# Modulated transformer layer with softmax attention, gated linear attention and gated MLP

A Trainium2 kernel in Tile, and a series of changes to it. Each change is traced through the code, then its result is given.

The kernel computes one layer for 256 tokens of width 2048, splitting operands into a `hi` part and a `lo` remainder so that TensorE accumulates three products per block in PSUM banks. Weights arrive by `load` on the sync queue, ScalarE and VectorE split them into "whi" and "wlo" tiles, and `proj_nat`, `proj_T` and `proj_pair` walk the row blocks two at a time. Each pair of row blocks calls `tick`, which runs deferred work, steps a generator in `beside` such as `gla_A` or `attend`, and paces background steps. Tiles share slots by tag, and semaphores follow the reads and writes in the order in which the code issues them. `add_manual_dep` places side work among the products, and `in_order` fixes the engine orders of the opening.

## The inputs

The reference program's inputs, by name, type and shape:

~~~text
x: float32 [1, 256, 2048]
c: float32 [1, 2048]
ctx: float32 [1, 256, 2048]
c_ctx: float32 [2048]
w_mod: float32 [1, 2048, 12288]
b_mod: float32 [1, 12288]
g_mix: float32 [1, 2048]
w_in: float32 [1, 2048, 13344]
q_norm: float32 [1, 128]
k_norm: float32 [1, 128]
attn_sink: float32 [1, 16]
w_gate_f: float32 [1, 16, 1024]
b_gate_f: float32 [1, 1024]
w_gate_b: float32 [1, 16, 1024]
b_gate_b: float32 [1, 1024]
gla_norm: float32 [1, 512]
w_attn_o: float32 [1, 2048, 2048]
w_gla_o: float32 [1, 2048, 2048]
w_out: float32 [1, 2048, 2048]
g_ffn: float32 [1, 2048]
w_up: float32 [1, 2048, 11264]
conv_w: float32 [1, 3, 11264]
conv_b: float32 [1, 11264]
w_down: float32 [1, 5632, 2048]
~~~

## The kernel

This version passes the check below. Parts that the changes do not touch are left out, as marked.

~~~python
from contextlib import ExitStack
import numpy as np
import concourse.bass as bass
import concourse.tile as tile
from concourse import mybir
F32 = mybir.dt.float32
F32R = mybir.dt.float32r
U8 = mybir.dt.uint8
AF = mybir.ActivationFunctionType
ALU = mybir.AluOpType
AX = mybir.AxisListType
PSUM = bass.MemoryType.PSUM
P = 128
D = 2048
T = 256
KT = D // P
HD = 128
GRID_W = 64
EPS = 1e-6
NEG = -3.0e38
ORDERED = (mybir.EngineType.PE, mybir.EngineType.DVE, mybir.EngineType.Activation)
QA, KA, VA, QB, KB, VB, RB = 0, 2048, 2560, 3072, 4096, 5120, 7168
LR, GA, GB = 9216, 9248, 11296
LEAD = 4
NCOL = 128 + 4 * 88 + 16
WARM = (1, 8, 4, 3, 8)
MODB = [(t, 1) for t in range(4)] + [(t, 2) for t in range(4, 16, 2)]
DFF = 5632
SCALE = HD ** -0.5
class Placed:
    def __init__(self, engine, place):
        self.engine, self.place = engine, place
    def __getattr__(self, name):
        f = getattr(self.engine, name)
        def call(*a, **k):
            return self.place(f(*a, **k))
        return call
def layer_kernel(ctx, tc, A, out):
    nc = tc.nc
    V, S, G, PE = nc.vector, nc.scalar, nc.gpsimd, nc.tensor
    pool = lambda *a, **k: ctx.enter_context(tc.tile_pool(*a, **k))
# ... lines 42 to 53 left out
    def M(name, shape, dt=F32):
        return big.tile(shape, dt, name=name, tag="M")
    def W2(tag, name, shape, dt=F32):
        return f2.tile(shape, dt, name=name, tag=tag, bufs=F2_BUFS[tag])
    def bank(name, shape=(P, 512), side=False):
        return ps.tile(list(shape), F32, name=name, tag="side" if side else "main", bufs=3 if side else 1)
    def split(hi, lo, src):
        S.activation(hi, src, AF.Copy)
        V.tensor_tensor(lo, src, hi.bitcast(F32), op=ALU.subtract)
    last, pin = [None], [None]
    def mm(*a, **k):
        last[0] = PE.matmul(*a, **k).ins
    def after(i):
        if pin[0] is not None:
            tc.add_manual_dep(i.ins, pin[0].name, mybir.DependencyInfo(
                mybir.DependencyClass.NoSync, mybir.DependencyReason.DATA), reason="place among the products")
        return i
    V = Placed(V, after)
    S = Placed(S, after)
    def mm_b(*a, **k):
        return after(PE.matmul(*a, **k))
    def turn_b(*a):
        return after(PE.transpose(*a))
    def here():
        return len(nc.cur_bb.bb.instructions)
    def in_order(start):
        before = {}
        for i in nc.cur_bb.bb.instructions[start:]:
            if i.engine in ORDERED:
                if i.engine in before:
                    tc.add_manual_dep(i, before[i.engine].name, mybir.DependencyInfo(
                        mybir.DependencyClass.NoSync, mybir.DependencyReason.DATA), reason="order of the program")
                before[i.engine] = i
    chain, gate = [None], []
    def load(dst, src):
        d = nc.sync.dma_start(dst, src).ins
        for g in gate:
            tc.add_manual_dep(d, g.name, mybir.DependencyInfo(
# ... lines 92 to 94 left out
        elif chain:
            tc.add_manual_dep(d, chain[-1].name, mybir.DependencyInfo(
# ... lines 97 to 100 left out
    cT = sm.tile([P, KT, 2], F32, name="cT", tag="t128", bufs=2)
    nc.scalar.dma_start(cT, A["k_cT"])
    sel = cst.tile([P, 34], F32, name="sel")
    nc.scalar.dma_start(sel, A["k_sel"])
    cols = cst.tile([P, NCOL], F32, name="cols")
    nc.scalar.dma_start(cols[:, 0:112], A["k_cols"][:, 0:112])
    ident = cst.tile([P, P], F32, name="ident")
    lmask = cst.tile([P, 7, P], U8, name="lmask")
    sink = cst.tile([P, 16], F32, name="sink")
    ones = cst.tile([P, P], F32, name="ones")
    cS = W2("fb", "cS", [P, KT, 32])
    ccol = cst.tile([P, KT], F32, name="ccol")
# ... lines 113 to 115 left out
    bsc1 = cst.tile([P, KT], F32, name="bsc1")
    bg_steps = []
    bg_rate = [0.0, 0.0]
    beside = []
    later = []
    count = [0]
    def defer(n, fn):
        later.append([n, fn])
    def flush():
        while later:
            later.pop(0)[1]()
    def tick():
        pin[0] = last[0]
        count[0] += 1
        for e in later:
            e[0] -= 1
        due = [e for e in later if e[0] < 0]
        later[:] = [e for e in later if e[0] >= 0]
        for e in due:
            e[1]()
        if beside:
            beside[2] += beside[1]
            while beside[2] >= 1.0:
                beside[2] -= 1.0
                next(beside[0], None)
        pace()
        pin[0] = None
    def pace():
        bg_rate[1] += bg_rate[0]
        while bg_rate[1] >= 1.0 and bg_steps:
            bg_rate[1] -= 1.0
            bg_steps.pop(0)()
    opening = [True]
    def wload(src):
        n = src.shape[0] // P
        raw = wr.tile([P, 2, 512], F32, name="raw", tag="raw")
        load(raw[:, 0:n, :], src.rearrange("(c p) d -> p c d", p=P))
        return raw
    def wsplit(src, raw=None):
        raw = raw or wload(src)
        with tc.high_priority():
            hi = wh.tile([P, 2, 512], F32R, name="whi", tag="whi")
            lo = wh.tile([P, 2, 512], F32R, name="wlo", tag="wlo")
            n = src.shape[0] // P
            split(hi[:, 0:n, :], lo[:, 0:n, :], raw[:, 0:n, :])
        return hi, lo
    def proj_nat(w, r0, c0, kts, lhs, evac, get=wsplit, spare=0, banks=None):
        go = banks is None
        if go:
            banks = [bank("acm") if spare < 0 and i == 0 else bank("acx", side=True) if i < spare else
                     acc.tile([P, 512], F32, name="acc", tag="acc") for i in range(len(lhs))]
        for k0 in kts[::2]:
            tick()
            nk = min(2, kts[-1] + 1 - k0)
            hi, lo = get(w[r0 + k0 * P:r0 + (k0 + nk) * P, c0:c0 + 512])
            for i, l in enumerate(lhs):
                for k in range(nk):
                    kt = k0 + k
                    ahi, alo = l(kt)
                    mm(banks[i], ahi, hi[:, k, :], start=(go and kt == kts[0]), stop=False)
                    mm(banks[i], alo, hi[:, k, :], start=False, stop=False)
            if opening[0]:
                pace()
            for i, l in enumerate(lhs):
                for k in range(nk):
                    kt = k0 + k
                    mm(banks[i], l(kt)[0], lo[:, k, :], start=False, stop=(evac is not None and kt == kts[-1]))
        if evac is None:
            return banks
        for i in range(len(lhs)):
            evac(i, banks[i])
    def proj_T(w, c0, kts, rhs, evac, get=wsplit, banks=None, spare=(), fs=range(4)):
        n = len(rhs)
        per = 2 // n
        go = banks is None
        if go:
            banks = [bank("acx", side=True) if i in spare else acc.tile([P, 512], F32, name="acc", tag="acc")
                     for i in range(len(fs) // per)]
        for k0 in kts[::2]:
            tick()
            nk = min(2, kts[-1] + 1 - k0)
            hi, lo = get(w[k0 * P:(k0 + nk) * P, c0:c0 + 512])
            for part in range(2):
                if part and opening[0]:
                    pace()
                for f in fs:
                    for k in range(nk):
                        kt = k0 + k
                        w_ = (lo if part else hi)[:, k, f * P:(f + 1) * P]
                        for i, r in enumerate(rhs):
                            b = (f % per) if n == 1 else i
                            o = banks[f // per][:, b * T:(b + 1) * T]
                            ahi, alo = r(kt)
                            mm(o, w_, ahi, start=(go and kt == kts[0] and b == 0 and part == 0),
                                      stop=(evac is not None and kt == kts[-1] and part == 1), skip_group_check=True)
                            if part == 0:
                                mm(o, w_, alo, start=False, stop=False, skip_group_check=True)
        if evac is None:
            return banks
        for i in range(len(banks)):
            evac(i, banks[i])
    def proj_pair(w, c0, kts, pair, banks, evac):
        for k0 in kts[::2]:
            tick()
            nk = min(2, kts[-1] + 1 - k0)
            hi, lo = wsplit(w[k0 * P:(k0 + nk) * P, c0:c0 + 512])
            for f in range(4):
                for k in range(nk):
                    mm(banks[f], hi[:, k, f * P:(f + 1) * P], pair(k0 + k),
                              start=(k0 + k == kts[0]), stop=False, skip_group_check=True)
            for f in range(4):
                for k in range(nk):
                    mm(banks[f][:, 0:T], lo[:, k, f * P:(f + 1) * P], pair(k0 + k)[:, 0, :],
                              start=False, stop=(k0 + k == kts[-1]), skip_group_check=True)
        for f in range(4):
            evac(f, banks[f])
    ALL = list(range(KT))
    def mod_both(b):
        t0, n = MODB[b]
        w = 2 * n * P
        nk = 2048 // w
        src = A[f"k_wm{b}"]
        raws, a, tr = [], [], []
        def get(i):
            raw = M("mraw", [P, nk, w])
            load(raw, src[i].rearrange("p (k w) -> p k w", k=nk))
            raws.append(raw)
        def step(i):
            if i == 0:
                a.append(bank(f"pm{b}", (P, w), side=True))
            for k in range(nk):
                kt = i * nk + k
                q = 32 * (kt % 4)
                PE.matmul(a[0][q:q + 32, :], cS[:, kt, :], raws[i][:, k, :], start=(kt < 4), stop=(kt >= 12))
            if i == 16 // nk - 1:
                copy()
        def copy():
            tr.append(W2("fb", "mtr", [P, w]))
            S.activation(tr[0], a[0], AF.Copy)
        def fold():
            pc = bank(f"pcol{b}", (P, 2, n, 2))
            for part in range(2):
                for j in range(n):
                    PE.matmul(pc[:, part, j, :], tr[0][:, (part * n + j) * P:(part * n + j + 1) * P], sel[:, 0:2],
                              start=True, stop=True)
            for part, dst, add in ((0, shift1, bmod), (1, scale1, bsc1)):
                V.tensor_tensor(dst[:, :, t0:t0 + n], pc[:, part].rearrange("p n s -> p s n"),
                                add[:, t0:t0 + n].unsqueeze(1).to_broadcast([P, 2, n]), op=ALU.add)
            d = scale1[:, :, t0:t0 + n]
            V.tensor_tensor(d, d, gmix[:, t0:t0 + n].unsqueeze(1).to_broadcast([P, 2, n]), op=ALU.mult)
        n_ = 16 // nk
        return [lambda i=i: get(i) for i in range(n_)], [lambda i=i: step(i) for i in range(n_)] + [fold]
    pcl_side = [True]
    def matvec(parts, put=lambda fn: defer(3, fn)):
        seq = [(part, j, k0) for part in parts for j in range(part[4]) for k0 in range(0, KT, 2)]
        raws, a = {}, []
        def get(i):
            if i < len(seq) and i not in raws:
                (w, c0, _, _, _, _), j, k0 = seq[i]
                raws[i] = wload(w[k0 * P:k0 * P + 256, c0 + j * 512:c0 + (j + 1) * 512])
        def step(i):
# ... lines 277 to 289 left out
            if k0 == KT - 2:
                tr = W2("mod", "mtr", [P, 16, 32])
                V.transpose(tr.rearrange("p a c -> p (a c)"), a[0])
                rs = sm.tile([P, 16], F32, name="mrs", tag="mrs", bufs=2)
# ... lines 294 to 305 left out
    def rows_from_cols(name, col):
        pt = bank("pt_" + name, (KT, P), side=True)
        turn_b(pt, col, ident)
        row = sm.tile([KT, P], F32, name="row", tag="t128", bufs=2)
        S.activation(row, pt, AF.Copy)
        d = dram.tile([KT, P], F32, name="d" + name)
        G.dma_start(d, row)
        r = M(name, [P, D])
        G.dma_start(r, d.rearrange("k p -> (k p)").partition_broadcast(P))
        return r
    shift1 = cst.tile([P, 2, KT], F32, name="shift1")
    scale1 = cst.tile([P, 2, KT], F32, name="scale1")
    shift2 = cst.tile([P, KT], F32, name="shift2")
    scale2 = cst.tile([P, KT], F32, name="scale2")
    gcol1 = cst.tile([P, KT], F32, name="gcol1")
    gcol2 = cst.tile([P, KT], F32, name="gcol2")
    s2w = cst.tile([P, 4], F32, name="s2w")
    def rms_scale(ss, n, shape):
        v = sm.tile(shape, F32, name="msq", tag="msq")
        r = sm.tile(shape, F32, name="rstd", tag="rstd")
        t = sm.tile(shape, F32, name="newt", tag="newt")
# ... lines 327 to 334 left out
    def token_rows(tag, name, cols):
        pr = bank("pr", (P, T), side=True)
        for t in range(2):
            dg = sm.tile([P, P], F32, name="dg", tag="t128", bufs=2)
            V.tensor_scalar(dg, ident, cols[:, t:t + 1], None, op0=ALU.mult)
            PE.matmul(pr[:, t * P:(t + 1) * P], ones[:, 0:P], dg, start=True, stop=True)
        r = W2(tag, name, [P, T])
        S.activation(r, pr, AF.Copy)
        return r
    groups = MODB
    xr, rrow1 = [], []
    def load_tokens(s):
        for h in range(2):
            xr.append(M(f"xr{s}{h}", [P, 8, T]))
            for q in (0, 4):
                load(xr[-1][:, q:q + 4, :], A["k_cxT" if s else "k_xT"][h, :, q:q + 4, :])
    def token_sum(s, q, to):
        x_ = xr[2 * s + q // 2][:, 4 * (q % 2):4 * (q % 2) + 4, :]
        sq = wr.tile([P, 4, T], F32, name="sq4", tag="raw")
        S.activation(sq, x_, AF.Square)
        V.tensor_tensor(sq[:, 0:2, :], sq[:, 0:2, :], sq[:, 2:4, :], op=ALU.add)
        for k in range(2):
            PE.matmul(to[:, s, :], ones[:, 0:P], sq[:, k, :], start=(s == 0 and q == 0 and k == 0),
                      stop=(q == 3 and k == 1), skip_group_check=True)
        warm(WARM[0])
    cold = []
    def warm(n):
        if not cold:
            cold.append(acc.tile([P, 512], F32, name="warm", tag="acc"))
        for _ in range(n):
            PE.matmul(cold[0][:, 0:P], ones[:, 0:P], ones[:, 0:P], start=True, stop=True)
    def token_factors(ps_):
        vt = wr.tile([P, 2, 2 * T], F32, name="vt", tag="raw")
# ... lines 368 to 378 left out
    def h_tok(s, t):
        return lambda kt: (hh[s][kt // 8][:, kt % 8, t * P:(t + 1) * P],
                           hl[s][kt // 8][:, kt % 8, t * P:(t + 1) * P])
    def h_all(s):
        return lambda kt: (hh[s][kt // 8][:, kt % 8, :], hl[s][kt // 8][:, kt % 8, :])
    h_x = [h_tok(0, 0), h_tok(0, 1)]
    h_xc = h_x + [h_tok(1, 0), h_tok(1, 1)]
    def affine_split(hi, lo, xk, row, scale, shift):
        V.scalar_tensor_tensor(xk, xk, scale, row, op0=ALU.mult, op1=ALU.mult)
        S.activation(hi, xk, AF.Identity, bias=shift)
        V.scalar_tensor_tensor(lo, xk, shift, hi.bitcast(F32), op0=ALU.add, op1=ALU.subtract)
# ... lines 390 to 403 left out
    def affine_lo(los):
        for lo, xk, sh, hi in los:
            end = V.scalar_tensor_tensor(lo, xk, sh, hi.bitcast(F32), op0=ALU.add, op1=ALU.subtract)
        return end.ins
    def affine_group(ss, t0, n):
        return affine_lo(affine_hi(ss, t0, n))
    def add_to(dst, first):
        def evac(i, b):
            if first:
                S.activation(dst(i), b, AF.Copy)
            else:
                V.tensor_tensor(dst(i), dst(i), b, op=ALU.add)
        return evac
# ... lines 417 to 447 left out
    def fetch(n=1):
        for _ in range(n):
# ... lines 450 to 452 left out
            if isinstance(src, tuple):
                kt, p = src
                raw = wr.tile([P, 2, 512], F32, name="raw", tag="raw")
# ... lines 456 to 465 left out
    def halve_hi():
        if loaded:
            raw = loaded.pop(0)
            hi = wh.tile([P, 2, 512], F32R, name="whi", tag="whi")
            lo = wh.tile([P, 2, 512], F32R, name="wlo", tag="wlo")
            S.activation(hi, raw, AF.Copy)
            half.append((raw, hi, lo))
    def halve_lo():
        if half:
            raw, hi, lo = half.pop(0)
            V.tensor_tensor(lo, raw, hi.bitcast(F32), op=ALU.subtract)
            ready.append((hi, lo))
    def halve():
        halve_hi()
        halve_lo()
    def take(_=None):
        fetch()
        halve()
        return ready.pop(0)
    def take_one():
        pair = []
        def kv(i):
            def get(_):
                if not pair:
                    pair.append(ready.pop(0))
                return tuple(x[:, i:i + 1, :] for x in pair[0])
            return get
# ... lines 493 to 500 left out
    ec = sm.tile([P, KT, 2], F32, name="ec", tag="t128", bufs=2)
# ... lines 502 to 538 left out
    def q_out(i0):
        return lambda i: qb0[i0 + i]
# ... lines 541 to 543 left out
    for gi, (t0, n) in enumerate(groups):
        kts = ALL[t0:t0 + n]
        run = runs[gi]
        more = gi + 1 < len(groups)
        if gi == 0:
            V.tensor_copy(ccol, cS[:, :, 0])
# ... lines 550 to 557 left out
        if n == 1:
            t, n_ = groups[gi + 1]
            pm, fold = mods[gi + 1][1][:-1], mods[gi + 1][1][-1]
            los = []
            first_ = lambda t=t, n_=n_, los=los: los.extend(affine_hi((0, 1), t, n_))
            last_ = lambda los=los: affine_lo(los)
            idle = lambda: None
            wait = (2, 1, 1, 0)[gi]
            bg_steps.extend([idle] * wait + pm + [lambda: (fold(), halve_hi(), first_()), lambda: (last_(), halve_lo())])
            bg_steps.append(halve)
            bg_rate[:] = [1.0, 0.0]
        elif more:
            bg_steps.extend(prep(gi + 1))
            bg_rate[:] = [1.5 * len(bg_steps) / (2 * len(run)) + 0.01, 0.0]
        one = take_one()
        for b in run:
            keep = more and (b == "V" if gi % 2 == 0 else b[0] == "Q")
            banks = held.pop(b, None)
            if b == "Q0" and "Q" in held:
                q4 = held.pop("Q")
                banks, held["Q1"] = q4[0:2], q4[2:4]
            evac = None if keep else add_to(outs[b], b[0] not in done)
            get = one[b] if n == 1 else take
            if b == "V":
                r = proj_nat(w_in, 0, VB, kts, h_xc, evac, get, 2, banks)
            elif b == "K":
                r = proj_T(w_in, KB, kts, [h_all(0), h_all(1)], evac, get, banks)
            elif b == "Q":
                r = proj_T(w_in, QB, kts, [h_all(0)], evac, get, banks, (2, 3), (4, 5, 6, 7, 0, 1, 2, 3))
            else:
                r = proj_T(w_in, C0[b], kts, [h_all(0)], evac, get, banks, (0, 1) if b == "Q1" else ())
            if keep:
                held[b] = r
            elif b != "Q0" or "Q1" not in run[run.index(b):]:
                done.add(b[0])
        while bg_steps:
            bg_steps.pop(0)()
    V.tensor_scalar(nbg, nbg, -1.0, None, op0=ALU.mult)
    in_order(opened)
    opening[0] = False
    chain.clear()
    wtm = M("wtm", [P, 1024])
# ... lines 600 to 631 left out
    ssg = sm.tile([P, 4, 2], F32, name="ssg", bufs=1)
    og = []
    def q_evac(half):
        def eq(i, b):
            S.activation(qbt[:, half * 4 + 2 * i:half * 4 + 2 * i + 2, :],
                         b.rearrange("p (f t) -> p f t", f=2), AF.Copy, scale=1.0 / 16)
        return eq
    def gla_A(h, kb, qb, res):
        k_ = kb[:, (h % 2) * 2:(h % 2) * 2 + 2, 0:T]
        kc = kb[:, (h % 2) * 2:(h % 2) * 2 + 2, T:2 * T]
        q_ = qb[:, 2 * h:2 * h + 2, :]
        R = M("segs", [P, 4, 2, T])
        PF, SB, SX, PX = (R[:, i] for i in range(4))
        G.memset(R[:, 2:4], 0.0)
        gc = []
        for d in range(2):
            g_ = W2("fc", "gc", [P, 2, T])
            for dt in range(2):
                f = 2 * h + dt
                pz = bank("pz", side=True)
                mm_b(pz, wg[:, f * P:(f + 1) * P], lr[:, d, :], start=True, stop=True)
                b = nbg[:, d * 8 + f:d * 8 + f + 1]
                e = W2("fb", "ge", [P, 512])
                S.activation(e, pz, AF.Abs, scale=-1.0, bias=b)
                mn = W2("fb", "gm", [P, 512])
                S.activation(mn, pz, AF.Relu, scale=-1.0, bias=b)
                S.activation(e, e, AF.Exp, scale=-1.0)
                S.activation(e, e, AF.Ln, bias=ones[:, 0:1])
                V.tensor_tensor((PF if d == 0 else SB)[:, dt, :], mn[:, 0:T], e[:, 0:T], op=ALU.add)
                G.tensor_tensor(g_[:, dt, :], mn[:, T:2 * T], e[:, T:2 * T], op=ALU.add)
            gc.append(g_)
            yield
        at = sm.tile([P, 2, P], F32, name="at", tag="at", bufs=1)
        pa = bank("pa", (P, 2, P), side=True)
        for t in range(2):
            for dt in range(2):
                mm_b(pa[:, t, :], k_[:, dt, t * P:(t + 1) * P], q_[:, dt, t * P:(t + 1) * P],
                          start=(dt == 0), stop=(dt == 1))
        V.tensor_scalar(at, pa, 2.0, None, op0=ALU.mult)
        def halves(x, m):
            v = x.rearrange("p d (n two h) -> p (d n) two h", two=2, h=m)
            return v[:, :, 0, :], v[:, :, 1, :]
        def products(lv, q2, k2):
            pa = bank("pa", (P, 2, P), side=True)
            for t in range(2):
                tq = t if lv < 7 else 1 - t
                for dt in range(2):
                    mm_b(pa[:, t, :], k2[:, dt, t * P:(t + 1) * P],
                              q2[:, dt, tq * P:(tq + 1) * P], start=(dt == 0), stop=(dt == 1))
            if lv < 7:
                V.copy_predicated(at, lmask[:, lv:lv + 1, :].to_broadcast([P, 2, P]), pa)
            else:
                split(ats[0][:, 0], ats[0][:, 1], at)
                split(ats[1][:, 0], ats[1][:, 1], pa)
        ats = [W2("fc", "ats", [P, 2, 2, P], F32R) for _ in range(2)]
        for lv in range(8):
            m = 1 << lv
            n = T // m
            pfL, pfR = halves(PF, m)
            sbL, sbR = halves(SB, m)
            sxL, sxR = halves(SX, m)
            pxL, pxR = halves(PX, m)
            q2 = W2("fa", "q2", [P, 2, T])
            qL, qR = halves(q2, m)
            S.activation(qR, pfR, AF.Exp, scale=-1.0 / 16)
            S.activation(qL, sbL, AF.Exp, scale=-1.0 / 16)
            V.tensor_tensor(q2, q2, q_, op=ALU.mult)
            k2 = k_
            if lv:
                k2 = W2("fa", "k2", [P, 2, T])
                kL, kR = halves(k2, m)
                S.activation(kL, sxL, AF.Exp, scale=-1.0 / 16)
                S.activation(kR, pxR, AF.Exp, scale=-1.0 / 16)
                V.tensor_tensor(k2, k2, k_, op=ALU.mult)
            if lv < 7:
                V.tensor_tensor(sxL, sxL, pfR[:, :, m - 1:m].to_broadcast([P, n, m]), op=ALU.add)
                V.tensor_tensor(pxR, pxR, sbL[:, :, 0:1].to_broadcast([P, n, m]), op=ALU.add)
            V.tensor_tensor(pfR, pfR, pfL[:, :, m - 1:m].to_broadcast([P, n, m]), op=ALU.add)
            V.tensor_tensor(sbL, sbL, sbR[:, :, 0:1].to_broadcast([P, n, m]), op=ALU.add)
            if lv:
                products(lv - 1, *prev)
            prev = q2, k2
            yield
        products(7, *prev)
        q2 = W2("fa", "q2", [P, 2, T])
        q3 = W2("fa", "q3", [P, 2, T])
        for dst, e in ((q2, PF), (q3, SB)):
            S.activation(dst, e, AF.Exp, scale=-1.0 / 16)
            V.tensor_tensor(dst, dst, q_, op=ALU.mult)
        kf = W2("fa", "kf", [P, 2, T])
        kg = W2("fa", "kg", [P, 2, T])
        tot = sm.tile([P, 2], F32, name="tot", tag="tot", bufs=2)
        one = ones[:, 0:1].to_broadcast([P, T])
        for dt in range(2):
            V.tensor_tensor_scan(kf[:, dt, :], one, gc[0][:, dt, :], 0.0, op0=ALU.mult, op1=ALU.add)
            V.memset(kg[:, dt, 0:1], 0.0)
            V.tensor_tensor_scan(kg[:, dt, 1:T], ones[:, 0:1].to_broadcast([P, T - 1]), gc[1][:, dt, 0:T - 1], 0.0,
                                 op0=ALU.mult, op1=ALU.add)
        V.tensor_scalar(tot, kf[:, :, T - 1], -1.0 / 16, None, op0=ALU.mult)
        for dt in range(2):
            S.activation(kf[:, dt, :], kf[:, dt, :], AF.Exp, scale=1.0 / 16, bias=tot[:, dt:dt + 1])
        S.activation(kg, kg, AF.Exp, scale=-1.0 / 16)
        V.tensor_tensor(kf, kf, kc, op=ALU.mult)
        V.tensor_tensor(kg, kg, kc, op=ALU.mult)
        yield
        yield
        pa = bank("pa", (P, 2, T), side=True)
        for t in range(2):
            for i, (kk, qq) in enumerate(((kf, q2), (kg, q3))):
                for dt in range(2):
                    mm_b(pa[:, t, :], kk[:, dt, t * P:(t + 1) * P], qq[:, dt, :],
                              start=(i == 0 and dt == 0), stop=(i == 1 and dt == 1))
        atc = [W2("fc", "atc", [P, 2, T], F32R) for _ in range(2)]
        split(atc[0], atc[1], pa)
        res.extend((ats, atc))
    def gla_o(h, a, vh, vl):
        ats, atc = a
        if h % 2 == 0:
            og.append(M(f"og{h}", [P, 2, 2, 512]))
        for t in range(2):
            po = bank("po", side=True)
            n = 0
            for s in range(4):
                if s < 2:
                    i = 0 if s == t else 1
                    ah, al = ats[i][:, 0, s, :], ats[i][:, 1, s, :]
                else:
                    ah = atc[0][:, s - 2, t * P:(t + 1) * P]
                    al = atc[1][:, s - 2, t * P:(t + 1) * P]
                for x_, y_ in ((ah, vh), (ah, vl), (al, vh)):
                    mm_b(po, x_, y_[:, s, :], start=(n == 0), stop=(n == 11))
                    n += 1
            S.activation(og[h // 2][:, h % 2, t, :], po, AF.Copy)
            junk = W2("fb", "junk", [P, 512])
            S.activation(junk, po, AF.Square, accum_out=ssg[:, h, t:t + 1])
    def v_block(c0, name, spare=0):
        vh, vl = M(name + "h", [P, 4, 512], F32R), M(name + "l", [P, 4, 512], F32R)
        proj_nat(w_in, 0, c0, ALL, h_xc, lambda i, b: split(vh[:, i, :], vl[:, i, :], b), spare=spare)
        return vh, vl
    w_up, w_down = A["w_up"][0], A["w_down"][0]
    sums = []
    def put_sum(fn):
        if up_stage:
            sums.append((count[0], fn))
        else:
            defer(3, fn)
    up_stage = []
    mods = [(w_mod, part * D, ccol, dst, 4, part * 16) for part, dst in
            ((2, gcol1), (3, shift2), (4, scale2), (5, gcol2))]
    bg_steps.extend(matvec(mods[:3], put_sum))
    bg_rate[:] = [0.3, 0.0]
    qbt = M("qb", [P, 8, T])
    for i in range(4):
        q_evac(i // 2)(i % 2, qb0[i])
    def with_gla(h, kb, block):
        res = []
        beside[:] = [gla_A(h, kb, qbt, res), 1.65, 0.0]
        v = block()
        for _ in beside[0]:
            pass
        beside.clear()
        return res, v
    def kb_block():
        kb = M("kb1", [P, 4, 512])
        proj_T(w_in, KB + 512, ALL, [h_all(0), h_all(1)], lambda i, b: S.activation(kb[:, i, :], b, AF.Copy))
        return kb
    a, kb1 = with_gla(0, kbt, kb_block)
    v = M("v0h", [P, 4, 512], F32R), M("v0l", [P, 4, 512], F32R)
# ... lines 800 to 821 left out
    def norm_rope(b, r, t, tag):
# ... lines 823 to 826 left out
        s4 = sm.tile([P, 4], F32, name="s4", tag="s4")
# ... lines 828 to 841 left out
    def ka_evac(i, b):
        z = norm_rope(b, rk if i < 2 else None, i % 2, "fa")
        def turn():
            pt = bank("ptk", (P, 4, P))
            for h in range(4):
                turn_b(pt[:, h, :], z[:, h, :], ident)
            split(kTh[:, :, i * P:(i + 1) * P], kTl[:, :, i * P:(i + 1) * P], pt)
        defer(2 + i, turn)
# ... lines 850 to 854 left out
    def qa_block(g):
        qT = M("qT", [P, 2, 4, T], F32R)
        def evac(t, b):
            z = norm_rope(b, rq, t, "fc")
            def turn():
                pt = bank("ptq", (P, 4, P))
                for h in range(4):
                    turn_b(pt[:, h, :], z[:, h, :], ident)
                split(qT[:, 0, :, t * P:(t + 1) * P], qT[:, 1, :, t * P:(t + 1) * P], pt)
            defer(2 + t, turn)
        proj_nat(w_in, 0, QA + g * 512, ALL, h_x, evac)
        return qT
    def attend(g, qT):
        if g % 2 == 0:
            oh.append(M(f"oh{g}", [P, 8, T], F32R))
            ol.append(M(f"ol{g}", [P, 8, T], F32R))
        for t in range(2):
            mx = sm.tile([P, 4], F32, name="mx", tag="mx")
            es = sm.tile([P, 4], F32, name="es", tag="es")
            ds_ = sm.tile([P, 4], F32, name="ds", tag="ds")
            sc = []
            for h in range(4):
                qh, ql = (qT[:, i, h, t * P:(t + 1) * P] for i in range(2))
                pS = bank("pS", side=True)
                mm_b(pS, qh, kTh[:, g, :], start=True, stop=False)
                mm_b(pS, qh, kTl[:, g, :], start=False, stop=False)
                mm_b(pS, ql, kTh[:, g, :], start=False, stop=True)
                s_ = W2("fa", "s", [P, 512])
                V.tensor_tensor_reduce(out=s_, in0=pS, in1=amask[:, t, :], scale=1.0, scalar=NEG,
                                       op0=ALU.add, op1=ALU.max, accum_out=mx[:, h:h + 1])
                sc.append(s_)
            sk = sink[:, 4 * g:4 * g + 4]
            V.scalar_tensor_tensor(mx, mx, SCALE, sk, op0=ALU.mult, op1=ALU.max)
            V.tensor_tensor(es, sk, mx, op=ALU.subtract)
            V.tensor_scalar(mx, mx, -1.0, None, op0=ALU.mult)
            S.activation(es, es, AF.Exp)
            for h in range(4):
                S.activation(sc[h], sc[h], AF.Exp, scale=SCALE, bias=mx[:, h:h + 1],
                             accum_out=ds_[:, h:h + 1])
            V.tensor_tensor(ds_, ds_, es, op=ALU.add)
            V.reciprocal(ds_, ds_)
            for h in range(4):
                V.tensor_scalar(sc[h], sc[h], ds_[:, h:h + 1], None, op0=ALU.mult)
            yield
            yield
            po = bank("poa", side=True)
            for k in range(4):
                pt = bank("ptp", (P, 4, P), side=True)
                for h in range(4):
                    turn_b(pt[:, h, :], sc[h][:, k * P:(k + 1) * P], ident)
                th = W2("fb", "pth", [P, 512], F32R)
                tl = W2("fb", "ptl", [P, 512], F32R)
                pf = pt.rearrange("p a b -> p (a b)")
                split(th, tl, pf)
                vk_h, vk_l = vah[:, k, g * P:(g + 1) * P], val[:, k, g * P:(g + 1) * P]
                mm_b(po, vk_h, th, start=(k == 0), stop=False)
                mm_b(po, vk_h, tl, start=False, stop=False)
                mm_b(po, vk_l, th, start=False, stop=(k == 3))
                if k in (1, 3):
                    yield
            q4 = slice((g % 2) * 4, (g % 2) * 4 + 4)
            split(oh[g // 2][:, q4, t * P:(t + 1) * P], ol[g // 2][:, q4, t * P:(t + 1) * P],
                  po.rearrange("p (a b) -> p a b", a=4))
    bg_rate[0] = 0.0
    qTs = qa_block(0)
    m1 = [[W2("fc", "m1", [P, 512]) for _ in range(2)]]
    def ga_block():
        proj_nat(w_in, 0, GA, ALL, h_x, lambda t, b: S.activation(m1[0][t], b, AF.Copy))
    for g in range(4):
        beside[:] = [attend(g, qTs), 1.4, -2.9]
        qTs = qa_block(g + 1) if g < 3 else ga_block()
        for _ in beside[0]:
            pass
        beside.clear()
    bg_rate[0] = 0.52
    glan = W2("fb", "glan", [P, 512])
# ... lines 931 to 933 left out
    gl = [M(f"gl{i}", [P, 8, T], F32R) for i in range(2)]
    def to_T(src, hi, lo, j, t):
        pt = bank("pto", (P, 4, P), side=True)
        for k in range(4):
            turn_b(pt[:, k, :], src[:, k * P:(k + 1) * P], ident)
        q4 = slice((j % 2) * 4, (j % 2) * 4 + 4)
        split(hi[j // 2][:, q4, t * P:(t + 1) * P], lo[j // 2][:, q4, t * P:(t + 1) * P], pt)
    for j in range(4):
        def rb_evac(t, b, j=j):
            o_ = og[j // 2][:, j % 2, t, :]
            s_ = W2("fc", "sr", [P, 512])
            S.activation(s_, b, AF.Silu)
            V.scalar_tensor_tensor(o_, o_, rg[:, j, t:t + 1], glan, op0=ALU.mult, op1=ALU.mult)
            V.tensor_tensor(s_, s_, o_, op=ALU.mult)
            defer(3 + t, lambda: to_T(s_, gh, gl, j, t))
        proj_nat(w_in, 0, RB + j * 512, ALL, h_x, rb_evac)
    def tok(hi, lo, t):
        return lambda kt: (hi[kt // 8][:, kt % 8, t * P:(t + 1) * P],
                           lo[kt // 8][:, kt % 8, t * P:(t + 1) * P])
    sig = []
    mh = [M(f"mh{i}", [P, 8, T], F32R) for i in range(2)]
# ... lines 955 to 961 left out
        def at_evac(t, b, a1=a1, j=j):
            if j == 0:
                S.activation(a1[t], a1[t], AF.Sigmoid)
            V.tensor_tensor(a1[t], b, a1[t], op=ALU.mult)
# ... lines 966 to 968 left out
        def mg_evac(t, b, j=j, a1=a1, a2=a2):
            V.tensor_tensor(a2[t], b, a2[t], op=ALU.mult)
            V.tensor_tensor(a2[t], a2[t], a1[t], op=ALU.add)
            defer(3 + t, lambda: to_T(a2[t], mh, ml, j, t))
# ... lines 973 to 983 left out
    ss1 = sm.tile([P, 2, 4], F32, name="ss1", bufs=1)
# ... lines 985 to 988 left out
    for j in range(4):
        def wo_evac(t, b, j=j):
# ... lines 991 to 1010 left out
            defer(1 + t, turn)
        proj_nat(A["w_out"][0], 0, j * 512, ALL, [tok(mh, ml, 0), tok(mh, ml, 1)], wo_evac)
    def second_norm():
        s1 = sm.tile([P, 2], F32, name="s1", bufs=1)
        V.tensor_reduce(s1, ss1, op=ALU.add, axis=AX.X)
        r1 = rms_scale(s1, D, [P, 2])
        def rows():
            pr = bank("pr", (P, T), side=True)
            for t in range(2):
                dg = sm.tile([P, P], F32, name="dg", tag="t128", bufs=2)
                V.tensor_scalar(dg, ident, r1[:, t:t + 1], None, op0=ALU.mult)
                mm_b(pr[:, t * P:(t + 1) * P], ones[:, 0:P], dg, start=True, stop=True)
            rrow2.append(W2("fb", "rrow", [P, T]))
            S.activation(rrow2[0], pr, AF.Copy)
            h2.extend(M(f"h2{i}", [P, 4, 2, T], F32R) for i in range(4))
            for kt in range(KT):
                xk = x1T[kt // 8][:, kt % 8, :]
                affine_split(h2[kt // 4][:, kt % 4, 0, :], h2[kt // 4][:, kt % 4, 1, :], xk, rrow2[0],
                             scale2[:, kt:kt + 1], shift2[:, kt:kt + 1])
        defer(0, rows)
# ... lines 1031 to 1033 left out
    def up_banks(side):
        if side:
            while sums and count[0] - sums[0][0] >= 4:
                defer(3, sums.pop(0)[1])
        two = [acc.tile([P, 512], F32, name="acc", tag="acc") for _ in range(2)]
        return two + [bank("accs", side=side or f) for f in range(2)]
    for half, blocks in enumerate((range(0, 6), range(6, 11))):
        n = len(blocks)
        ah, al = [], []
        for i, j in enumerate(blocks):
            if i % 2 == 0:
                ah.append(M("ah", [P, 8, T], F32R))
                al.append(M("al", [P, 8, T], F32R))
            if j == 1:
                bg_steps.extend(matvec(mods[3:], put_sum))
                bg_rate[:] = [0.45, 0.0]
            u = [[W2("fc", "u", [P, 2, T]) for _ in range(2)] for _ in range(2)]
            def up_evac(f, b, side, j=j, u=u, i=i, ah=ah, al=al):
                p_ = f // 2
                uu = u[side][p_]
                d = uu[:, f % 2, :]
                fi = side * 44 + j * 4 + f
                us = W2("fa", "us", [P, T])
                S.activation(us, b[:, T:2 * T], AF.Copy)
                V.tensor_tensor(us, b[:, 0:T], us, op=ALU.add)
                if j == 0 and side == 0:
                    V.tensor_tensor(us, us, rrow2[0], op=ALU.mult)
                    S.activation(us, us, AF.Identity, bias=s2w[:, f:f + 1])
                S.activation(d, us, AF.Identity, scale=cw1[:, fi:fi + 1], bias=cb[:, fi:fi + 1])
                V.scalar_tensor_tensor(d[:, 1:T], us[:, 0:T - 1], cw0[:, fi:fi + 1], d[:, 1:T],
                                       op0=ALU.mult, op1=ALU.add)
                V.scalar_tensor_tensor(d[:, 0:T - 1], us[:, 1:T], cw2[:, fi:fi + 1], d[:, 0:T - 1],
                                       op0=ALU.mult, op1=ALU.add)
                if f % 2 == 0:
                    return
                if side == 0:
                    S.activation(uu, uu, AF.Silu)
                else:
                    V.tensor_tensor(uu, uu, u[0][p_], op=ALU.mult)
                    q = slice((i % 2) * 4 + 2 * p_, (i % 2) * 4 + 2 * p_ + 2)
                    split(ah[i // 2][:, q, :], al[i // 2][:, q, :], uu)
            for side in range(2):
                hin = h2u if j == 0 and side == 0 else h2
                proj_pair(w_up, side * DFF + j * 512, ALL, lambda kt, hin=hin: hin[kt // 4][:, kt % 4, :, :],
                          up_banks(side), lambda f, b, side=side: up_evac(f, b, side))
        if half == 0:
            assert not bg_steps
            while sums:
                sums.pop(0)[1]()
            flush()
            gate2 = rows_from_cols("gate2", gcol2)
        for j in range(4):
            def dn_evac(t, b, j=j, half=half, gate2=gate2):
                js = slice(j * 512, (j + 1) * 512)
                y = W2("fc", "yd", [P, 512])
                V.tensor_tensor(y, b, gate2[:, js], op=ALU.mult)
                if half == 0:
                    V.tensor_tensor(x1[t][:, js], x1[t][:, js], y, op=ALU.add)
                else:
                    V.tensor_tensor(y, x1[t][:, js], y, op=ALU.add)
                    nc.sync.dma_start(out[0, t * P:(t + 1) * P, js], y)
            proj_nat(w_down, blocks[0] * 512, j * 512, list(range(n * 4)), [tok(ah, al, 0), tok(ah, al, 1)],
                     dn_evac)
def _consts():
    p = np.arange(P)
    ident = np.eye(P, dtype=np.float32)
    sel = np.zeros((P, 34), np.float32)
    sel[p, p % 32] = 1.0
    sel[:, 32] = p % 32 < 16
    sel[:, 33] = p % 32 >= 16
    lmask = np.zeros((P, 7, P), np.uint8)
    for lv in range(7):
        lmask[:, lv, :] = ((p[:, None] >> lv) ^ (p[None, :] >> lv)) == 1
    amask = np.zeros((P, 2, 512), np.float32)
    amask[:, 0, P:2 * P] = np.where(p[None, :] <= p[:, None], 0.0, NEG)
    amask[:, 1, 0:P] = np.where(p[None, :] >= p[:, None], 0.0, NEG)
    t = np.arange(T)
    n_freq = HD // 4
    inv = (np.float32(10000.0) ** (-np.arange(n_freq, dtype=np.float32) / np.float32(n_freq))).astype(np.float32)
    row = (t // GRID_W).astype(np.float32)
    col = (t % GRID_W).astype(np.float32)
    ang = np.concatenate([row[:, None] * inv, col[:, None] * inv], axis=1).astype(np.float32)
    c, s = np.cos(ang), np.sin(ang)
    tab = np.stack([np.concatenate([c, c], 1), np.concatenate([-s, s], 1)], axis=1).astype(np.float32)
    rope = np.ascontiguousarray(tab.reshape(2, P, 2, P).transpose(1, 0, 2, 3))
    return {"k_ident": ident, "k_sel": sel, "k_lmask": lmask,
            "k_amask": amask, "k_rope": rope}
# ... lines 1121 to 1137 left out
_INS = ["x", "w_mod", "w_in", "q_norm", "k_norm", "attn_sink",
        "w_gate_f", "w_gate_b", "gla_norm", "w_attn_o", "w_gla_o", "w_out",
        "w_up", "w_down"]
def kernel(**inputs):
# ... lines 1142 to 1149 left out
    for name, v in data.items():
        a = np.ascontiguousarray(v)
        arrays[f"in_{name}"] = a
        aps[name] = nc.dram_tensor(f"in_{name}", a.shape, mybir.dt.from_np(a.dtype), kind="ExternalInput").ap()
    out = nc.dram_tensor("out_0", (1, T, D), F32, kind="ExternalOutput").ap()
# ... lines 1155 to 1160 left out
~~~

## The check

Each version is built for the chip and then run in the instruction-level simulator with its race detector on. The run must end, and the outputs must be finite and agree with the reference within bounds. A version can fail by a data race (a PSUM bank conflict among them), a semaphore race, a deadlock, NaN or inf, wrong values, a read of memory that it has not written, or a refusal by the build. The simulator fills memory that was never written with NaN and refuses most reads of bytes that still belong to an earlier tile. Tile gives a tile its slot at its first write; tiles of one tag take their slots in the order in which the code first writes them, while other ready work may be reordered; a deadlock over slots is found when the kernel is built.

## Change 1, to the kernel above

~~~diff
--- before.py
+++ after.py
@@ -214,21 +214,31 @@
             return banks
         for i in range(len(banks)):
             evac(i, banks[i])
+    low = []
+    def drain():
+        while low:
+            low.pop(0)()
     def proj_pair(w, c0, kts, pair, banks, evac):
+        def low_product(f, k, lo, xk, end):
+            mm(banks[f][:, 0:T], lo[:, k, f * P:(f + 1) * P], xk[:, 0, :], start=False, stop=end,
+               skip_group_check=True)
+            if end:
+                evac(f, banks[f])
         for k0 in kts[::2]:
             tick()
             nk = min(2, kts[-1] + 1 - k0)
             hi, lo = wsplit(w[k0 * P:(k0 + nk) * P, c0:c0 + 512])
+            mine = []
             for f in range(4):
                 for k in range(nk):
-                    mm(banks[f], hi[:, k, f * P:(f + 1) * P], pair(k0 + k),
-                              start=(k0 + k == kts[0]), stop=False, skip_group_check=True)
-            for f in range(4):
-                for k in range(nk):
-                    mm(banks[f][:, 0:T], lo[:, k, f * P:(f + 1) * P], pair(k0 + k)[:, 0, :],
-                              start=False, stop=(k0 + k == kts[-1]), skip_group_check=True)
-        for f in range(4):
-            evac(f, banks[f])
+                    xk = pair(k0 + k)
+                    mm(banks[f], hi[:, k, f * P:(f + 1) * P], xk,
+                       start=(k0 + k == kts[0]), stop=False, skip_group_check=True)
+                    mine.append(lambda a=(f, k, lo, xk, k0 + k == kts[-1]): low_product(*a))
+                    if low:
+                        low.pop(0)()
+            drain()
+            low.extend(mine)
     ALL = list(range(KT))
     def mod_both(b):
         t0, n = MODB[b]
@@ -1076,6 +1086,7 @@
                 hin = h2u if j == 0 and side == 0 else h2
                 proj_pair(w_up, side * DFF + j * 512, ALL, lambda kt, hin=hin: hin[kt // 4][:, kt % 4, :, :],
                           up_banks(side), lambda f, b, side=side: up_evac(f, b, side))
+        drain()
         if half == 0:
             assert not bg_steps
             while sums:
~~~

The change holds back `proj_pair`'s products with `lo`, issuing them among the next step's `hi` products, across calls too, with each `evac` after its bank's last product and a `drain()` before the down projection. Two things are to be checked: whether every bank from `up_banks` can get its slot while earlier banks await `evac`, and whether each held `lo` keeps its `wlo` slot until its products have read it.

`up_banks` takes two `acc` banks per call, plus one "main" and one "side" for `side` 0 or two "side" for `side` 1. `kb_block` already uses four `acc` banks at once, and `bank` gives one "main" and three "side". Two adjacent calls need exactly four, one and three, so they fit. Each held lambda carries its own `lo`, whose slot stays taken until its last read. The new `lo` is read only after `drain()`, so waiting for the old one closes no circle.

The callback is `lambda f, b, side=side: up_evac(f, b, side)`. It binds `side` but looks up `up_evac` when called. The last eight held products of `j` 0, `side` 1 run in the first step of `j` 1, after `up_evac` was defined again with the new `u`.

At `f` 1, `V.tensor_tensor(uu, uu, u[0][p_], op=ALU.mult)` reads `u[0][0]` of `j` 1. Its first write is issued one call later, so the bytes still belong to an earlier "fc" tile. Column `fi` is also four too high, 49 instead of 45 here, but that only spoils values; the read is refused first.

Verdict: it reads memory that it has not written, or goes out of bounds.

Result: the version read memory that it had not written, or went out of bounds.

~~~text
RuntimeError: Attempt to read data for sbuf tensor u_11400 (id: 1647) accessed memory that's potentially conflicting with
  - yo_10906 (line 57, 
~~~

## Change 2, to the kernel above

~~~diff
--- before.py
+++ after.py
@@ -133,12 +133,21 @@
         later[:] = [e for e in later if e[0] >= 0]
         for e in due:
             e[1]()
+        aside()
+        pace()
+        pin[0] = None
+    def aside():
         if beside:
             beside[2] += beside[1]
             while beside[2] >= 1.0:
                 beside[2] -= 1.0
                 next(beside[0], None)
-        pace()
+    def half_tick():
+        if opening[0]:
+            pace()
+            return
+        pin[0] = last[0]
+        aside()
         pin[0] = None
     def pace():
         bg_rate[1] += bg_rate[0]
@@ -174,8 +183,7 @@
                     ahi, alo = l(kt)
                     mm(banks[i], ahi, hi[:, k, :], start=(go and kt == kts[0]), stop=False)
                     mm(banks[i], alo, hi[:, k, :], start=False, stop=False)
-            if opening[0]:
-                pace()
+            half_tick()
             for i, l in enumerate(lhs):
                 for k in range(nk):
                     kt = k0 + k
@@ -196,8 +204,8 @@
             nk = min(2, kts[-1] + 1 - k0)
             hi, lo = get(w[k0 * P:(k0 + nk) * P, c0:c0 + 512])
             for part in range(2):
-                if part and opening[0]:
-                    pace()
+                if part:
+                    half_tick()
                 for f in fs:
                     for k in range(nk):
                         kt = k0 + k
@@ -658,9 +666,22 @@
                 S.activation(e, e, AF.Exp, scale=-1.0)
                 S.activation(e, e, AF.Ln, bias=ones[:, 0:1])
                 V.tensor_tensor((PF if d == 0 else SB)[:, dt, :], mn[:, 0:T], e[:, 0:T], op=ALU.add)
-                G.tensor_tensor(g_[:, dt, :], mn[:, T:2 * T], e[:, T:2 * T], op=ALU.add)
+                G.tensor_tensor(g_[:, dt, d:T], mn[:, T:2 * T - d], e[:, T:2 * T - d], op=ALU.add)
+                if d:
+                    G.memset(g_[:, dt, 0:1], 0.0)
             gc.append(g_)
             yield
+        kf, kg = gc
+        def scans():
+            tot = sm.tile([P, 2], F32, name="tot", tag="tot", bufs=2)
+            one = ones[:, 0:1].to_broadcast([P, T])
+            for x_ in gc:
+                for dt in range(2):
+                    V.tensor_tensor_scan(x_[:, dt, :], one, x_[:, dt, :], 0.0, op0=ALU.mult, op1=ALU.add)
+            V.tensor_scalar(tot, kf[:, :, T - 1], -1.0 / 16, None, op0=ALU.mult)
+            for dt in range(2):
+                S.activation(kf[:, dt, :], kf[:, dt, :], AF.Exp, scale=1.0 / 16, bias=tot[:, dt:dt + 1])
+            S.activation(kg, kg, AF.Exp, scale=-1.0 / 16)
         at = sm.tile([P, 2, P], F32, name="at", tag="at", bufs=1)
         pa = bank("pa", (P, 2, P), side=True)
         for t in range(2):
@@ -711,6 +732,11 @@
             if lv:
                 products(lv - 1, *prev)
             prev = q2, k2
+            if lv == 2:
+                scans()
+            if lv == 4:
+                V.tensor_tensor(kf, kf, kc, op=ALU.mult)
+                V.tensor_tensor(kg, kg, kc, op=ALU.mult)
             yield
         products(7, *prev)
         q2 = W2("fa", "q2", [P, 2, T])
@@ -718,21 +744,6 @@
         for dst, e in ((q2, PF), (q3, SB)):
             S.activation(dst, e, AF.Exp, scale=-1.0 / 16)
             V.tensor_tensor(dst, dst, q_, op=ALU.mult)
-        kf = W2("fa", "kf", [P, 2, T])
-        kg = W2("fa", "kg", [P, 2, T])
-        tot = sm.tile([P, 2], F32, name="tot", tag="tot", bufs=2)
-        one = ones[:, 0:1].to_broadcast([P, T])
-        for dt in range(2):
-            V.tensor_tensor_scan(kf[:, dt, :], one, gc[0][:, dt, :], 0.0, op0=ALU.mult, op1=ALU.add)
-            V.memset(kg[:, dt, 0:1], 0.0)
-            V.tensor_tensor_scan(kg[:, dt, 1:T], ones[:, 0:1].to_broadcast([P, T - 1]), gc[1][:, dt, 0:T - 1], 0.0,
-                                 op0=ALU.mult, op1=ALU.add)
-        V.tensor_scalar(tot, kf[:, :, T - 1], -1.0 / 16, None, op0=ALU.mult)
-        for dt in range(2):
-            S.activation(kf[:, dt, :], kf[:, dt, :], AF.Exp, scale=1.0 / 16, bias=tot[:, dt:dt + 1])
-        S.activation(kg, kg, AF.Exp, scale=-1.0 / 16)
-        V.tensor_tensor(kf, kf, kc, op=ALU.mult)
-        V.tensor_tensor(kg, kg, kc, op=ALU.mult)
         yield
         yield
         pa = bank("pa", (P, 2, T), side=True)
@@ -785,7 +796,7 @@
         q_evac(i // 2)(i % 2, qb0[i])
     def with_gla(h, kb, block):
         res = []
-        beside[:] = [gla_A(h, kb, qbt, res), 1.65, 0.0]
+        beside[:] = [gla_A(h, kb, qbt, res), 0.83, 0.0]
         v = block()
         for _ in beside[0]:
             pass
~~~

The change steps `beside` from `half_tick` as well as `tick`, lowers the rate in `with_gla` to 0.83, and forms `kf` and `kg` in place in the `gc` tiles during the level loop. Two things are to be checked: whether `turn` has written each part of `qT` before `attend` reads it, and whether `gc`, `ats` and `atc` can all get their `fc` slots in order.

`qa_block` queues its writes with `defer(2 + t, turn)`, and only `tick` lowers those counts, so `turn` runs in the third tick for `t` 0 and the fourth for `t` 1. `beside` starts `attend` at -2.9 with rate 1.4, and `aside` now adds that rate in each `tick` and each `half_tick`. The sum is -1.5 after tick 1, -0.1 after its half tick and 1.3 in tick 2.

The first `next` therefore comes in tick 2. There `mm_b(pS, qh, kTh[:, g, :], start=True, stop=False)` reads `qT` one tick before `split` in `turn` first writes it. The read is issued ahead of the write, so no dependency holds it back. `qT` has no slot yet, and the read meets bytes of an earlier "M" tile.

The "fc" tiles are first written as two `gc`, two `ats`, two `atc`. `gc` is last read by the final `pa` products, and `split(atc[0], atc[1], pa)` needs those anyway, so `atc` can wait for `gc` without a circle. In the kernel above `gc` is likewise still read after `ats` is first written, so holding both is not new. That place holds.

Verdict: it reads memory that it has not written, or goes out of bounds.

Result: the version read memory that it had not written, or went out of bounds.

~~~text
RuntimeError: Attempt to read data for sbuf tensor qT_5077 (id: 562) accessed memory that's potentially conflicting with
  - v3h_3806 (line 55, 
~~~

## Change 3, to the kernel above

~~~diff
--- before.py
+++ after.py
@@ -133,12 +133,21 @@
         later[:] = [e for e in later if e[0] >= 0]
         for e in due:
             e[1]()
+        aside()
+        pace()
+        pin[0] = None
+    def aside():
         if beside:
             beside[2] += beside[1]
             while beside[2] >= 1.0:
                 beside[2] -= 1.0
                 next(beside[0], None)
-        pace()
+    def half_tick():
+        if opening[0]:
+            pace()
+            return
+        pin[0] = last[0]
+        aside()
         pin[0] = None
     def pace():
         bg_rate[1] += bg_rate[0]
@@ -174,8 +183,7 @@
                     ahi, alo = l(kt)
                     mm(banks[i], ahi, hi[:, k, :], start=(go and kt == kts[0]), stop=False)
                     mm(banks[i], alo, hi[:, k, :], start=False, stop=False)
-            if opening[0]:
-                pace()
+            half_tick()
             for i, l in enumerate(lhs):
                 for k in range(nk):
                     kt = k0 + k
@@ -196,8 +204,8 @@
             nk = min(2, kts[-1] + 1 - k0)
             hi, lo = get(w[k0 * P:(k0 + nk) * P, c0:c0 + 512])
             for part in range(2):
-                if part and opening[0]:
-                    pace()
+                if part:
+                    half_tick()
                 for f in fs:
                     for k in range(nk):
                         kt = k0 + k
@@ -658,9 +666,22 @@
                 S.activation(e, e, AF.Exp, scale=-1.0)
                 S.activation(e, e, AF.Ln, bias=ones[:, 0:1])
                 V.tensor_tensor((PF if d == 0 else SB)[:, dt, :], mn[:, 0:T], e[:, 0:T], op=ALU.add)
-                G.tensor_tensor(g_[:, dt, :], mn[:, T:2 * T], e[:, T:2 * T], op=ALU.add)
+                G.tensor_tensor(g_[:, dt, d:T], mn[:, T:2 * T - d], e[:, T:2 * T - d], op=ALU.add)
+                if d:
+                    G.memset(g_[:, dt, 0:1], 0.0)
             gc.append(g_)
             yield
+        kf, kg = gc
+        def scans():
+            tot = sm.tile([P, 2], F32, name="tot", tag="tot", bufs=2)
+            one = ones[:, 0:1].to_broadcast([P, T])
+            for x_ in gc:
+                for dt in range(2):
+                    V.tensor_tensor_scan(x_[:, dt, :], one, x_[:, dt, :], 0.0, op0=ALU.mult, op1=ALU.add)
+            V.tensor_scalar(tot, kf[:, :, T - 1], -1.0 / 16, None, op0=ALU.mult)
+            for dt in range(2):
+                S.activation(kf[:, dt, :], kf[:, dt, :], AF.Exp, scale=1.0 / 16, bias=tot[:, dt:dt + 1])
+            S.activation(kg, kg, AF.Exp, scale=-1.0 / 16)
         at = sm.tile([P, 2, P], F32, name="at", tag="at", bufs=1)
         pa = bank("pa", (P, 2, P), side=True)
         for t in range(2):
@@ -718,21 +739,6 @@
         for dst, e in ((q2, PF), (q3, SB)):
             S.activation(dst, e, AF.Exp, scale=-1.0 / 16)
             V.tensor_tensor(dst, dst, q_, op=ALU.mult)
-        kf = W2("fa", "kf", [P, 2, T])
-        kg = W2("fa", "kg", [P, 2, T])
-        tot = sm.tile([P, 2], F32, name="tot", tag="tot", bufs=2)
-        one = ones[:, 0:1].to_broadcast([P, T])
-        for dt in range(2):
-            V.tensor_tensor_scan(kf[:, dt, :], one, gc[0][:, dt, :], 0.0, op0=ALU.mult, op1=ALU.add)
-            V.memset(kg[:, dt, 0:1], 0.0)
-            V.tensor_tensor_scan(kg[:, dt, 1:T], ones[:, 0:1].to_broadcast([P, T - 1]), gc[1][:, dt, 0:T - 1], 0.0,
-                                 op0=ALU.mult, op1=ALU.add)
-        V.tensor_scalar(tot, kf[:, :, T - 1], -1.0 / 16, None, op0=ALU.mult)
-        for dt in range(2):
-            S.activation(kf[:, dt, :], kf[:, dt, :], AF.Exp, scale=1.0 / 16, bias=tot[:, dt:dt + 1])
-        S.activation(kg, kg, AF.Exp, scale=-1.0 / 16)
-        V.tensor_tensor(kf, kf, kc, op=ALU.mult)
-        V.tensor_tensor(kg, kg, kc, op=ALU.mult)
         yield
         yield
         pa = bank("pa", (P, 2, T), side=True)
@@ -785,7 +791,7 @@
         q_evac(i // 2)(i % 2, qb0[i])
     def with_gla(h, kb, block):
         res = []
-        beside[:] = [gla_A(h, kb, qbt, res), 1.65, 0.0]
+        beside[:] = [gla_A(h, kb, qbt, res), 0.83, 0.0]
         v = block()
         for _ in beside[0]:
             pass
@@ -921,7 +927,7 @@
     def ga_block():
         proj_nat(w_in, 0, GA, ALL, h_x, lambda t, b: S.activation(m1[0][t], b, AF.Copy))
     for g in range(4):
-        beside[:] = [attend(g, qTs), 1.4, -2.9]
+        beside[:] = [attend(g, qTs), 0.7, -2.9]
         qTs = qa_block(g + 1) if g < 3 else ga_block()
         for _ in beside[0]:
             pass
~~~

The change steps `beside` from `half_tick` too, about halves the rates of `gla_A` and `attend`, names the `gc` tiles `kf` and `kg`, defines `scans`, and removes the later block that built them. Two things are to be checked: whether `turn` has written `qT` before `attend` reads it, and whether `kf` and `kg` hold the scanned, exponentiated values times `kc` when the last `pa` products read them.

`defer(2 + t, turn)` falls due in the third tick for `t` 0 and the fourth for `t` 1, and `tick` runs due work before `aside`. With rate 0.7 from -2.9, the sum first reaches 1 at the sixth addition, the half tick after tick 3. `attend` reads the second half of `qT` on its fifth `next`, at the twelfth addition, after tick 4. Both reads follow their writes, so this place holds.

The gate loop writes `mn` plus `e` into the two `gc` tiles, and `kf, kg = gc` only names them. `scans` holds the running sums, `tot` and the exponentials, but no line calls `scans()`. The removed block also held both multiplications by `kc`, so `kc` is now assigned and never read.

The last `pa` products thus take raw per-token gate terms as `kk`, with no decay and no keys. Every column is written, `kg` column 0 by `G.memset`, so no read is refused. `split(atc[0], atc[1], pa)` passes the wrong sums to `gla_o`, which adds them into every head's output.

Verdict: it gives wrong values.

Result: the version gave wrong values.

~~~text
output 0 (1, 256, 2048): relative error 3.737e-01 (under 2e-2 is asked for); farthest at (0, 2, 1154): 12.604705810546875 for 88.6063461303711
~~~

## Change 4, to the kernel above

~~~diff
--- before.py
+++ after.py
@@ -1037,6 +1037,23 @@
                 defer(3, sums.pop(0)[1])
         two = [acc.tile([P, 512], F32, name="acc", tag="acc") for _ in range(2)]
         return two + [bank("accs", side=side or f) for f in range(2)]
+    def down(r0, j, kts, lhs, evac, tail):
+        if not tail:
+            proj_nat(w_down, r0, j * 512, kts, lhs, evac)
+            return
+        banks = proj_nat(w_down, r0, j * 512, kts[:-4], lhs, None)
+        parts = []
+        for k0 in kts[-4::2]:
+            tick()
+            parts.append((k0, wsplit(w_down[r0 + k0 * P:r0 + (k0 + 2) * P, j * 512:(j + 1) * 512])))
+        for i in range(2):
+            for k0, (hi, lo) in parts:
+                for k in range(2):
+                    ahi, alo = lhs[i](k0 + k)
+                    mm(banks[i], ahi, hi[:, k, :], start=False, stop=False)
+                    mm(banks[i], alo, hi[:, k, :], start=False, stop=False)
+                    mm(banks[i], ahi, lo[:, k, :], start=False, stop=(k0 + k == kts[-1]))
+            evac(i, banks[i])
     for half, blocks in enumerate((range(0, 6), range(6, 11))):
         n = len(blocks)
         ah, al = [], []
@@ -1092,8 +1109,8 @@
                 else:
                     V.tensor_tensor(y, x1[t][:, js], y, op=ALU.add)
                     nc.sync.dma_start(out[0, t * P:(t + 1) * P, js], y)
-            proj_nat(w_down, blocks[0] * 512, j * 512, list(range(n * 4)), [tok(ah, al, 0), tok(ah, al, 1)],
-                     dn_evac)
+            down(blocks[0] * 512, j, list(range(n * 4)), [tok(ah, al, 0), tok(ah, al, 1)], dn_evac,
+                 half == 1 and j == 3)
 def _consts():
     p = np.arange(P)
     ident = np.eye(P, dtype=np.float32)
~~~

The change gives the last down projection a tail: the final four row blocks of `w_down` are split first, then multiplied bank by bank, with `evac` after each bank. Two things are to be checked: whether both `hi`/`lo` pairs in `parts` can hold `whi` and `wlo` slots at once, and whether each bank receives every product of `kts` exactly once, in one accumulation, before `evac` reads it.

In the tail `half` is 1, `n` is 5 and `kts` is 0 to 19, so `parts` holds the pairs for `k0` 16 and 18. The six products of each bank with the first pair need only that pair, `lhs` and their own bank. `mm` sets no placement edge, and `in_order(opened)` ran before these products were issued. If the second pair had to wait for a slot, both banks' products with the first pair would still be ready and would free it. No circle closes, whatever the slot count.

`proj_nat` over `kts[:-4]` gives each bank 16 times 3 products, with `start` only at block 0 and, `evac` being `None`, no `stop`. The tail adds 4 times 3 with `start=False`, making 60, which is three for each of 20 blocks. The rows end at 3072 + 2560 = 5632, which is `DFF`.

`stop` falls on block 19's `lo` product, the last for that bank, and `evac` follows it. While VectorE reads bank 0, TensorE writes bank 1, and the Trainium skill's PSUM page allows accesses to different banks.

Verdict: it passes the check.

Result: the version passed the check.

## Change 5, on top of change 4

~~~diff
--- before.py
+++ after.py
@@ -133,12 +133,21 @@
         later[:] = [e for e in later if e[0] >= 0]
         for e in due:
             e[1]()
+        aside()
+        pace()
+        pin[0] = None
+    def aside():
         if beside:
             beside[2] += beside[1]
             while beside[2] >= 1.0:
                 beside[2] -= 1.0
                 next(beside[0], None)
-        pace()
+    def half_tick():
+        if opening[0]:
+            pace()
+            return
+        pin[0] = last[0]
+        aside()
         pin[0] = None
     def pace():
         bg_rate[1] += bg_rate[0]
@@ -174,8 +183,7 @@
                     ahi, alo = l(kt)
                     mm(banks[i], ahi, hi[:, k, :], start=(go and kt == kts[0]), stop=False)
                     mm(banks[i], alo, hi[:, k, :], start=False, stop=False)
-            if opening[0]:
-                pace()
+            half_tick()
             for i, l in enumerate(lhs):
                 for k in range(nk):
                     kt = k0 + k
@@ -196,8 +204,8 @@
             nk = min(2, kts[-1] + 1 - k0)
             hi, lo = get(w[k0 * P:(k0 + nk) * P, c0:c0 + 512])
             for part in range(2):
-                if part and opening[0]:
-                    pace()
+                if part:
+                    half_tick()
                 for f in fs:
                     for k in range(nk):
                         kt = k0 + k
@@ -658,9 +666,22 @@
                 S.activation(e, e, AF.Exp, scale=-1.0)
                 S.activation(e, e, AF.Ln, bias=ones[:, 0:1])
                 V.tensor_tensor((PF if d == 0 else SB)[:, dt, :], mn[:, 0:T], e[:, 0:T], op=ALU.add)
-                G.tensor_tensor(g_[:, dt, :], mn[:, T:2 * T], e[:, T:2 * T], op=ALU.add)
+                G.tensor_tensor(g_[:, dt, d:T], mn[:, T:2 * T - d], e[:, T:2 * T - d], op=ALU.add)
+                if d:
+                    G.memset(g_[:, dt, 0:1], 0.0)
             gc.append(g_)
             yield
+        kf, kg = gc
+        def scans():
+            tot = sm.tile([P, 2], F32, name="tot", tag="tot", bufs=2)
+            one = ones[:, 0:1].to_broadcast([P, T])
+            for x_ in gc:
+                for dt in range(2):
+                    V.tensor_tensor_scan(x_[:, dt, :], one, x_[:, dt, :], 0.0, op0=ALU.mult, op1=ALU.add)
+            V.tensor_scalar(tot, kf[:, :, T - 1], -1.0 / 16, None, op0=ALU.mult)
+            for dt in range(2):
+                S.activation(kf[:, dt, :], kf[:, dt, :], AF.Exp, scale=1.0 / 16, bias=tot[:, dt:dt + 1])
+            S.activation(kg, kg, AF.Exp, scale=-1.0 / 16)
         at = sm.tile([P, 2, P], F32, name="at", tag="at", bufs=1)
         pa = bank("pa", (P, 2, P), side=True)
         for t in range(2):
@@ -711,6 +732,11 @@
             if lv:
                 products(lv - 1, *prev)
             prev = q2, k2
+            if lv == 2:
+                scans()
+            if lv == 4:
+                V.tensor_tensor(kf, kf, kc, op=ALU.mult)
+                V.tensor_tensor(kg, kg, kc, op=ALU.mult)
             yield
         products(7, *prev)
         q2 = W2("fa", "q2", [P, 2, T])
@@ -785,7 +811,7 @@
         q_evac(i // 2)(i % 2, qb0[i])
     def with_gla(h, kb, block):
         res = []
-        beside[:] = [gla_A(h, kb, qbt, res), 1.65, 0.0]
+        beside[:] = [gla_A(h, kb, qbt, res), 0.83, 0.0]
         v = block()
         for _ in beside[0]:
             pass
@@ -921,7 +947,7 @@
     def ga_block():
         proj_nat(w_in, 0, GA, ALL, h_x, lambda t, b: S.activation(m1[0][t], b, AF.Copy))
     for g in range(4):
-        beside[:] = [attend(g, qTs), 1.4, -2.9]
+        beside[:] = [attend(g, qTs), 0.7, -2.9]
         qTs = qa_block(g + 1) if g < 3 else ga_block()
         for _ in beside[0]:
             pass
~~~

The change steps `beside` from `half_tick` too, about halves its rates, and adds in-place scans and `kc` multiplications of the `gc` tiles inside the level loop, ahead of the existing block that builds `kf` and `kg`. Two things are to be checked: whether `gc` holds the values that block's `tensor_tensor_scan` calls need, and whether `turn` has written `qT` before `attend` reads it.

At `lv` 2, `scans()` replaces each `gc` tile by its running sum and then by an exponential, with `kf` and `kg` naming `gc[0]` and `gc[1]`. At `lv` 4 both are multiplied by `kc`. After the level loop the older block makes new `kf` and `kg` tiles under "fa" and scans `gc[0][:, dt, :]` and `gc[1][:, dt, 0:T - 1]` into them.

That block needs raw gate terms, but `gc` already holds decayed keys. It sums those along the tokens, takes a second exponential and multiplies by `kc` again; for `kg` it also shifts a second time. All the bytes are written and `gc` still owns its slots, so no read is refused. The last `pa` products use these tiles, and `atc` carries the wrong sums into `gla_o`.

`turn` runs in ticks 3 and 4. From -2.9 at 0.7, `attend` makes its first `next` at the sixth addition, the half tick after tick 3. Its fifth, which reads the second half of `qT`, comes at the twelfth, after tick 4. That place holds.

Verdict: it gives wrong values.

Result: the version gave wrong values.

~~~text
output 0 (1, 256, 2048): relative error 3.129e-01 (under 2e-2 is asked for); farthest at (0, 2, 1154): 12.3490629196167 for 88.6063461303711
~~~

## Change 6, to the kernel above

~~~diff
--- before.py
+++ after.py
@@ -563,7 +563,7 @@
             last_ = lambda los=los: affine_lo(los)
             idle = lambda: None
             wait = (2, 1, 1, 0)[gi]
-            bg_steps.extend([idle] * wait + pm + [lambda: (fold(), halve_hi(), first_()), lambda: (last_(), halve_lo())])
+            bg_steps.extend([idle] * (wait + len(pm) - 1) + [lambda pm=pm: [f() for f in pm]] + [lambda: (fold(), halve_hi(), first_()), lambda: (last_(), halve_lo())])
             bg_steps.append(halve)
             bg_rate[:] = [1.0, 0.0]
         elif more:
@@ -658,9 +658,22 @@
                 S.activation(e, e, AF.Exp, scale=-1.0)
                 S.activation(e, e, AF.Ln, bias=ones[:, 0:1])
                 V.tensor_tensor((PF if d == 0 else SB)[:, dt, :], mn[:, 0:T], e[:, 0:T], op=ALU.add)
-                G.tensor_tensor(g_[:, dt, :], mn[:, T:2 * T], e[:, T:2 * T], op=ALU.add)
+                G.tensor_tensor(g_[:, dt, d:T], mn[:, T:2 * T - d], e[:, T:2 * T - d], op=ALU.add)
+                if d:
+                    G.memset(g_[:, dt, 0:1], 0.0)
             gc.append(g_)
             yield
+        kf, kg = gc
+        def scans():
+            tot = sm.tile([P, 2], F32, name="tot", tag="tot", bufs=2)
+            one = ones[:, 0:1].to_broadcast([P, T])
+            for x_ in gc:
+                for dt in range(2):
+                    V.tensor_tensor_scan(x_[:, dt, :], one, x_[:, dt, :], 0.0, op0=ALU.mult, op1=ALU.add)
+            V.tensor_scalar(tot, kf[:, :, T - 1], -1.0 / 16, None, op0=ALU.mult)
+            for dt in range(2):
+                S.activation(kf[:, dt, :], kf[:, dt, :], AF.Exp, scale=1.0 / 16, bias=tot[:, dt:dt + 1])
+            S.activation(kg, kg, AF.Exp, scale=-1.0 / 16)
         at = sm.tile([P, 2, P], F32, name="at", tag="at", bufs=1)
         pa = bank("pa", (P, 2, P), side=True)
         for t in range(2):
~~~

The change runs all steps of `pm` in one background slot after idle ones, writes `gc[1]` one column later behind a zero, and defines `scans` beside the existing block. Two things are to be checked: whether the `mraw` tiles can keep their `M` slots until the grouped steps without blocking other loads, and whether the existing scan over `gc[1]` gives each column of `kg` its required sum.

`pm` has two steps for `gi` 0 to 2 and four for `gi` 3. There were `wait` idle steps ahead of them; now there are `wait + len(pm) - 1`, and the group stands where the last step stood. The `mraw` reads of every step but the last move back by one to three paces. In an `n == 1` run the printed getter of `take_one` takes its tiles from `ready`, and `halve_hi` takes its raw tile from `loaded`, so no printed line of that window loads an "M" tile. As far as the printed lines show, the order of loads against reads is kept, and this place holds.

For `d` 1 the gate loop now writes raw term c-1 into column c of `gc[1]` and zero into column 0. The existing block still scans `gc[1][:, dt, 0:T - 1]` into `kg[:, dt, 1:T]`. Column c needs raw terms 0 to c-1, but it gets only 0 to c-2; column 1 gets zero.

Each missing term is positive, being a `Relu` plus the log of a number above one. After `S.activation(kg, kg, AF.Exp, scale=-1.0 / 16)`, 255 of 256 columns are too large by a factor of the exponential of that term over 16. At a zero logit that is about 4 percent, far above rounding, and it passes through `pa` and `atc` to the output.

Verdict: it gives wrong values.

Result: the version gave wrong values.

~~~text
output 0 (1, 256, 2048): relative error 2.506e-02 (under 2e-2 is asked for); farthest at (0, 255, 782): 7.390045642852783 for 16.081539154052734
~~~
